# A change to a kernel

A Trainium2 kernel in raw Bass. Each change is traced through the code before it is run; then its result is given, and at the end why.

## The inputs

From the reference program:

~~~python
D_MODEL = 1024
BATCH = 1
SEQ = 256
DEPTH = 2
DEC_BATCH = 1
DEC_SEQ = 1024
PAST_LEN = 512
GRID_W = 64
DN_DK = 128
DN_DV = 128
DN_HEADS = (D_MODEL // 2) // DN_DV
DN_WIDTH = DN_HEADS * DN_DV
DN_CHUNK = 64
CONV_W = 3
SC_GROUPS = 4
SC_WIDTH = D_MODEL // 4
FO_GROUPS = 4
FO_GROUP_W = (D_MODEL // 4) // FO_GROUPS
FO_WIDTH = FO_GROUPS * FO_GROUP_W
D_MIX = DN_WIDTH + SC_WIDTH + FO_WIDTH
IN_SPLITS = (3 * DN_WIDTH, DN_WIDTH, DN_HEADS, DN_HEADS, DN_HEADS, DN_HEADS,
             SC_WIDTH, SC_WIDTH, SC_WIDTH, FO_WIDTH)
D_IN = sum(IN_SPLITS)
N_EXPERTS = 16
EC_CAPACITY = 2
D_EXPERT = 1024
N_MOD = 6
RMS_EPS = 1e-6
POS_BASE = 10000.0
kernel_name = 'hybrid_deltanet_conv_fourier_ec_diffusion_step'
_drawn_inputs = setup_inputs
def setup_inputs(seed: int = 0) -> dict:
    key = jax.random.key(seed)
    ks = jax.random.split(key, 24)
    f32 = jnp.float32
    nrm = lambda k, shape, s: jax.random.normal(k, shape, f32) * s
    dt = jnp.exp(jax.random.uniform(ks[11], (DEPTH, 2, DN_HEADS), f32,
                                    minval=math.log(1e-3), maxval=math.log(1e-1)))
    return {
        'x_prompt': nrm(ks[0], (BATCH, SEQ, D_MODEL), 1.0),
        'x_sample': nrm(ks[1], (DEC_BATCH, DEC_SEQ, D_MODEL), 1.0),
        'state_delta': nrm(ks[2], (DEC_BATCH, DEPTH, 2, DN_HEADS, DN_DK, DN_DV), DN_DK ** -0.5),
        'c': nrm(ks[3], (DEC_BATCH, D_MODEL), 1.0),
        'c_ctx': nrm(ks[4], (D_MODEL,), 1.0),
        'w_ada': nrm(ks[5], (DEPTH, D_MODEL, N_MOD * D_MODEL), 0.5 * D_MODEL ** -0.5),
        'b_ada': nrm(ks[6], (DEPTH, N_MOD * D_MODEL), 0.02),
        'norm1_w': 1.0 + nrm(ks[7], (DEPTH, D_MODEL), 0.02),
        'norm2_w': 1.0 + nrm(ks[8], (DEPTH, D_MODEL), 0.02),
        'w_in': nrm(ks[9], (DEPTH, D_MODEL, D_IN), D_MODEL ** -0.5),
        'dn_conv_w': nrm(ks[10], (DEPTH, CONV_W, 3 * DN_WIDTH), CONV_W ** -0.5),
        'dn_a_log': jnp.log(jax.random.uniform(ks[12], (DEPTH, 2, DN_HEADS), f32, minval=1.0, maxval=16.0)),
        'dn_dt_bias': jnp.log(jnp.expm1(dt)),
        'dn_norm_w': 1.0 + nrm(ks[13], (DEPTH, DN_DV), 0.02),
        'sc_conv_w': nrm(ks[14], (DEPTH, CONV_W, SC_WIDTH), CONV_W ** -0.5),
        'w_out': nrm(ks[15], (DEPTH, D_MIX, D_MODEL), D_MIX ** -0.5),
        'w_router': nrm(ks[16], (DEPTH, D_MODEL, N_EXPERTS), D_MODEL ** -0.5),
        'w_gate': nrm(ks[17], (DEPTH, N_EXPERTS, D_MODEL, D_EXPERT), D_MODEL ** -0.5),
        'w_up': nrm(ks[18], (DEPTH, N_EXPERTS, D_MODEL, D_EXPERT), D_MODEL ** -0.5),
        'w_down': nrm(ks[19], (DEPTH, N_EXPERTS, D_EXPERT, D_MODEL), D_EXPERT ** -0.5),
        'final_norm_w': 1.0 + nrm(ks[20], (D_MODEL,), 0.02),
    }
def setup_inputs(seed=0):
    import zlib
    import numpy as np
    out = dict(_drawn_inputs(seed))
    spreads = {}
    factors = {'state_delta': 5.7, 'norm2_w': 6.567, 'dn_norm_w': 8.0, 'final_norm_w': 2.945}
    for name, (base, spread) in spreads.items():
        noise = np.random.default_rng([zlib.crc32(name.encode()), seed]).standard_normal(out[name].shape)
        drawn = base * np.exp(spread * noise) if base else spread * noise
        out[name] = jnp.asarray(drawn.astype(out[name].dtype))
    for name, factor in factors.items():
        out[name] = (out[name] * factor).astype(out[name].dtype)
    return out
~~~

## The kernel

This version passes the check below. Parts that the changes do not touch are left out, as marked.

~~~python
from contextlib import ExitStack
import concourse.bass as bass
from concourse import mybir
F32 = mybir.dt.float32
BF16 = mybir.dt.bfloat16
U32 = mybir.dt.uint32
I32 = mybir.dt.int32
ALU = mybir.AluOpType
ACT = mybir.ActivationFunctionType
AX = mybir.AxisListType
ds = bass.ds
P = 128
D = 1024
KT = D // P
DEPTH = 2
LAT, CTX = 1024, 256
LT, CT = LAT // P, CTX // P
T = LT + CT
N = T * P
# ... lines 20 to 23 left out
EXPERTS = 16
CAPL, CAPC = 2 * LAT // EXPERTS, 2 * CTX // EXPERTS
CAP = CAPL + CAPC
LEVELS = [1, 2, 4, 8, 16, 32, 64]
EPS = 1e-6
BANK = 512
R_ADA, R_N1, R_N2, R_DNC, R_SCC, R_DNN = 0, 48, 56, 64, 100, 106
ROWS = 107
SH1, SC1, G1, SH2, SC2, G2 = 0, 8, 16, 24, 32, 40
Q_G, Q_NB, Q_B, Q_GC, Q_EG, Q_KEND, Q_END, Q_GL = range(8)
# ... lines 34 to 45 stand in the diff
        def sem(name):
            return ctx.enter_context(nc.semaphore(name))
        ring = sb("ring", [P, 6 * 4096])
        hT = ring[:, 0:KT * N].rearrange("p (k n) -> p k n", k=KT)
        yT = ring[:, KT * N:2 * KT * N]
        hw = ring[:, 2 * KT * N:].rearrange("p (j k c) -> p j k c", j=4, k=KT)
        area = sb("area", [P, 19200])
# ... lines 53 to 56 left out
        def pair(at):
            return area[:, at:at + 2560].rearrange("p (d c n) -> p d c n", d=2, n=P)
# ... lines 59 to 65 stand in the diff
            view = pair_of[:, 0, a:b, :]
            return bass.AP(view.tensor, view.offset, [view.ap[0], (2 * s, (b - a) * P // (2 * s)), (N + s, 2), (1, s)])
        def blocks(ap, s):
            return ap.rearrange("p c n -> p (c n)").rearrange("p (a h n) -> p a h n", h=2, n=s)
        spare = [area[:, at:at + N] for at in range(6400, 16640, N)]
        oo = area[:, 8960:10240].rearrange("p (c n) -> p c n", n=P)
        chain = sb("chain", [P, 4, 4, P])
        cst = sb("cst", [P, NCONST])
        ident, ones, triF, triB, strictF, strictB = (cst[:, P * i:P * i + P] for i in range(6))
# ... lines 75 to 78 left out
        eps_col = cst[:, P * 17:P * 17 + 1]
        qscale_col = cst[:, P * 17 + 1:P * 17 + 2]
        middle_col = cst[:, P * 17 + 2:P * 17 + 3]
        LM = sb("LM", [P, T, P])
# ... lines 83 to 88 left out
        A1 = sb("A1", [P, KT, 2])
        A2 = sb("A2", [P, KT, 2])
# ... lines 91 to 99 stand in the diff
        def ada_buffers(region):
            cut = region.rearrange("p (i k c) -> p i k c", i=5, k=KT)
            return [cut[:, 0], cut[:, 1]], cut[:, 2], cut[:, 3:5].rearrange("p i k c -> p (i k) c")
        ada_w = yT[:, 4 * N:4 * N + 4096].rearrange("p (k c) -> p k c", k=KT)
        ada_rows = yT[:, 4 * N + 4096:8 * N].rearrange("p (g c) -> p g c", g=2)
# ... lines 105 to 107 left out
                                               for i in range(4))
        hs = sb("hs", [P, 8, 2, T])
# ... lines 110 to 116 stand in the diff
        curi = sb("curi", [P, 2, 2], U32)
        xt = [area[:, 1024 * i:1024 * i + 1024] for i in range(2)]
# ... lines 119 to 146 left out
        QUARTERS, QW = P // CAPC, D // (P // CAPC)
# ... lines 148 to 153 left out
        ps = ctx.enter_context(nc.psum_tensor("ps", [P, 8 * BANK], F32))
        PAB = [ps[:, 0:N], ps[:, 4 * BANK:4 * BANK + N]]
        GATE_TILES = [b // P for a, b in SPANS]
        GATE_ROWS = ps[:, 7 * BANK:8 * BANK]
        FILL = [ps[:, 3 * BANK:4 * BANK], ps[:, 7 * BANK:8 * BANK]]
# ... lines 159 to 163 left out
        def chunks(ap):
            return ap.rearrange("p (c n) -> p c n", n=P)
        def spread(col, n):
            return col.unsqueeze(len(col.shape)).to_broadcast(list(col.shape) + [n])
        def over(mat, n):
            return mat.unsqueeze(1).to_broadcast([P, n, P])
        local = []
        def lsem(name):
            s = sem(name)
            local.append(s)
            return s
        stored = lsem("stored")
        dve_step, pool_step = lsem("dve_step"), lsem("pool_step")
        shared = [lsem(f"phase_count{i}") for i in range(28)]
        (consts_in, pos_in, cond_ps, cond_ready, ada0_ps, row_pos_ps, pos_added, vectors_ps,
         vectors_ready, mod_rows_ready, mod_cols_ps) = shared[0:11]
        ada0_in, cond_zero = shared[11:15], shared[15]
        (gate_weights_in, xn_ready, x_squares, xnT_ps, hT_dve, hT_act, inv_ms, inv_rms, gate_rows_ps, gate_rows_sb) = (
# ... lines 182 to 189 stand in the diff
         h2_act, x2_squares, x2_inv_ms, x2_inv_rms, logits_exp, logits_max, mix_added, lists_ready,
         first_token_set, diag2_ready, g2_ps, logit_rows_ps, logit_rows_sb) = shared[0:20] + shared[22:24]
        x2_in = shared[20:22]
        (norm_w_in, y_squares, y_inv_ms, y_inv_rms, y_ready) = shared[0:5]
        hs_ready, hcw_ready, conv0 = (lsem(x) for x in (
            "hs_ready", "hcw_ready", "conv0"))
        ada_in = [lsem("ada_in0"), lsem("ada_in1")]
        ada_rows_sb, ada_rows_ps, ada_ps = lsem("ada_rows_sb"), lsem("ada_rows_ps"), lsem("ada_ps")
        ks_ps, vprime, vnew_ps, vnew_sb, upd_ps, o_half, o_done = (lsem(x) for x in (
            "ks_ps", "vprime", "vnew_ps", "vnew_sb", "upd_ps", "o_half", "o_done"))
# ... lines 200 to 212 stand in the diff
        ring_landed = [sem(f"ring_landed{i}") for i in range(6)]
        ring_free = [sem(f"ring_free{i}") for i in range(6)]
        epoch = []
        for b in range(2):
            e = {n: sem(f"{n}{b}") for n in (
# ... lines 218 to 223 left out
        ep_arrive = [sem(f"ep_arrive{b}") for b in range(2)]
        ep_go = [{x: sem(f"ep_go_{x}{b}") for x in ("pe", "act", "dve")} for b in range(2)]
        scattered = [sem("scattered_lat"), sem("scattered_ctx")]
# ... lines 227 to 245 left out
        def aff_tile(t):
            j, at = (t, 0) if t < 4 else (t - 4, 32) if t < LT else (t - LT, 64)
# ... lines 248 to 264 left out
        def meet(eng, who):
            eng.drain().then_inc(arrive, 1)
            eng.wait_ge(go[who], 1)
            eng.sem_clear(go[who])
# ... lines 269 to 295 left out
        ys_t = y_sample[0].rearrange("(t p) d -> t p d", p=P)
# ... lines 297 to 303 stand in the diff
            def load_ring(slot, e):
# ... lines 305 to 309 left out
            def take(s):
                sp.wait_ge(s, 1)
                sp.sem_clear(s)
# ... lines 313 to 348 left out
            for l in range(DEPTH):
# ... lines 350 to 359 left out
                if l == 0:
                    sp.wait_ge(cond_zero, 2)
                    first_weights()
                    for t in range(LT):
                        sp.wait_ge(pos_added, 2 * (t + 1))
                        sp.dma_start(xres_t[t], x0[t]).then_inc(x_kept, 16)
                    sp.dma_start(xres[LAT:N, :], x_prompt[0]).then_inc(x_kept, 16)
# ... lines 367 to 372 left out
                meet(sp, "sp")
                def head(h, following):
                    for s in range(2):
                        sp.dma_start(chain[:, s, 0], sd[ds(l * 8 + h + 4 * s, 1)].rearrange("a k v -> (a k) v")
# ... lines 377 to 382 stand in the diff
                    take(hw_free[0])
# ... lines 384 to 386 left out
                    sp.wait_ge(x_kept, 16 * (LT + 1))
                    sp.wait_ge(state_ready, 4 * CT)
# ... lines 389 to 465 left out
        def _(pe):
            mm = nc.tensor.matmul
            def transposes(dst, src, n=P):
                return nc.tensor.transpose(dst, src, ident[0:src.shape[0], 0:src.shape[0]])
# ... lines 470 to 498 left out
            def project(j, dst, part=range(KT)):
                for k in part:
                    for a, b in SPANS:
                        last = mm(dst[:, a:b], hw[:, j, k, :], hT[:, k, a:b], start=(k == 0), stop=(k == KT - 1))
                return last
            for l in range(DEPTH):
# ... lines 505 to 510 left out
                for t in range(T + 1):
                    if t < T:
                        pe.wait_ge(xn_ready, t + 1)
                        for k in range(KT):
                            if t >= 2 and t % 2 == 0 and k % 4 == 0:
                                pe.wait_ge((hT_act, hT_dve)[k // 4], 2 * t)
                            at = 2 * P * k + P * (t % 2)
# ... lines 518 to 534 left out
                    elif t > GATE_TILES[0]:
                        first_q(0, 2)
# ... lines 537 to 542 stand in the diff
                       start=True, stop=True)
                meet(pe, "pe")
                with nc.Fori(0, HEADS, engines=(mybir.EngineType.PE,), hint_back_edge=True) as h:
                    def ada_products(g):
                        pe.wait_ge(ada_in[g], 16)
                        for k in range(KT):
                            q = k % 4
# ... lines 550 to 575 stand in the diff
                        for _ in range(min(n, len(z_steps))):
                            k, half = z_steps.pop(0)
                            a, b = SPANS[half]
                            last = mm(FILL[half], hw[:, 3, k, :], hT[:, k, a:b], start=(k == 0), stop=(k == KT - 1))
# ... lines 580 to 598 stand in the diff
                                      start=True, stop=True)
                        last.then_inc(gram_ps, 1)
                    z_fill(4)
                    for g, (a, b) in enumerate(SETS):
                        pe.wait_ge(decayed, g + 1)
# ... lines 604 to 607 left out
                    pe.wait_ge(silu_done, 3)
                    for g, (a, b) in enumerate(SETS):
                        for cc in range(a, b):
                            last = transposes(chunks(BACK[g])[:, cc - a], chunks(v_silu)[:, cc])
                        last.then_inc(vtok_ps, 1)
# ... lines 613 to 675 left out
                    pe.wait_ge(fill_out, 3)
                    pe.wait_ge(qk_masked, 2)
# ... lines 678 to 684 stand in the diff
                                pe.wait_ge(state_ready, PREV[n] + 1)
                            elif x == 3:
# ... lines 687 to 695 left out
                        if step == 0:
                            pe.wait_ge(ada_rows_sb, 2)
                            pe.wait_ge(u_merged, 3 * len(LEVELS))
# ... lines 699 to 714 left out
                    for m in range(8):
                        last = transposes(chunks(FILL[m // 4])[:, m % 4], ada_rows[:, m // 4, P * (m % 4):P * (m % 4) + P])
                    last.then_inc(ada_ps, 1)
# ... lines 718 to 729 stand in the diff
                    for j in range(4):
                        n = 4 * t + j
# ... lines 732 to 778 left out
                for t in range(2):
# ... lines 780 to 788 left out
                    at = rest * BANK
# ... lines 790 to 799 left out
                def mix_part(i, half, ks):
                    at = (2 * (i % 2) + half) * BANK
# ... lines 802 to 869 left out
                def gather_T(b):
                    E = epoch[b]
# ... lines 872 to 885 left out
                with nc.Fori(0, EXPERTS // 2, engines=(mybir.EngineType.PE,), hint_back_edge=True) as i:
                    for b in range(2):
                        E = epoch[b]
                        pe.wait_ge(E["xe_sb"], 10)
                        for m in range(KT):
# ... lines 891 to 896 left out
                            for i in range(2):
                                at = (4 + m % 2) * BANK + CAP * i
# ... lines 899 to 911 left out
                        for half in range(2):
                            arrived(4 + half)
                            at = (6 + half) * BANK
# ... lines 915 to 918 left out
                        for k in range(KT):
                            for j in range(QUARTERS):
                                at = QW * (j % 2)
# ... lines 922 to 933 left out
        def _(act):
# ... lines 935 to 963 left out
            for l in range(DEPTH):
                for t in range(T + 1):
# ... lines 966 to 973 left out
                    if t >= 2 and t % 2 == 0:
                        u, s = t - 2, int(t - 2 >= LT)
                        act.wait_ge(xnT_ps, u + 2)
                        for k in range(4):
                            f(hT[:, k, P * u:P * u + 2 * P], ps[:, 2 * P * k:2 * P * k + 2 * P], ACT.Identity,
                              scale=A1[:, k, s:s + 1], bias=mod[:, SH1 + k, s:s + 1]).then_inc(hT_act, 1)
# ... lines 980 to 988 left out
                f(gs[:, Q_B], gate[:, 0:8], ACT.Exp, scale=-1.0).then_inc(gate_exp, 1)
                f(alog[:, 0, :], alog[:, 0, :], ACT.Exp).then_inc(gate_exp, 1)
                act.wait_ge(gate_abs, 1)
                f(gate_gc, gate_gc, ACT.Exp, scale=-1.0).then_inc(gate_log, 1)
                act.wait_ge(gate_abs, 2)
                f(gate_gl, gate_eg, ACT.Ln).then_inc(gate_log, 1)
                def squares(finished):
                    for n, cc in finished:
                        act.wait_ge(o_done, n + 1)
                        f(PP[:, cc], oo[:, cc], ACT.Square, accum_out=small[:, cc:cc + 1]).then_inc(o_sq, 1)
                with act.Fori(0, HEADS) as h:
                    def silu(j):
                        act.wait_ge(conv_done, j + 1)
                        dst = (kq[:, :, 1], kq[:, :, 0], chunks(v_silu))[j]
# ... lines 1003 to 1012 stand in the diff
                                act.wait_ge(gate_sums, 2)
# ... lines 1014 to 1024 stand in the diff
                                act.wait_ge(x_kept, 16 * (LT + 1))
                        f(spare[j], PAB[1 - j % 2], ACT.Copy, scale=hcw[:, 3 + j:4 + j]).then_inc(conv0, 1)
# ... lines 1027 to 1039 stand in the diff
                            last = f(vtok[:, cc], chunks(BACK[g])[:, cc - a], ACT.Copy, scale=key_norm[:, cc:cc + 1])
                        last.then_inc(vtok_ready, 1)
                    for i in range(6):
                        for g, (a, b) in enumerate(SETS):
                            act.wait_ge(prod_ps, 3 * i + g + 1)
                            f(PP[:, a:b], chunks(PROD[g])[:, 0:b - a], ACT.Copy).then_inc(prod_sb, 1)
                        for g, (a, b) in enumerate(SETS[0:3 if i < 5 else 0]):
                            act.wait_ge(back_ps, 3 * i + g + 1)
                            f(RS[:, a:b], chunks(BACK[g])[:, 0:b - a], ACT.Copy).then_inc(back_sb, 1)
                        if i == 0:
                            act.wait_ge(fill_ps, 1)
                            for half in range(2):
                                f(zT[:, 512 * half:512 * half + 512], FILL[half], ACT.Silu).then_inc(z_out, 1)
# ... lines 1053 to 1076 left out
                    f(small[:, 20:20 + T], small[:, 10:10 + T], ACT.Sqrt).then_inc(o_rms, 1)
                    meet(act, "act")
                for t in range(2):
# ... lines 1080 to 1085 stand in the diff
                    act.wait_ge(branch_ps, 4 * t + 3)
                    act.sem_inc(hw_free[1], 1)
                    f(spare[4 + t], PAB[0], ACT.Copy).then_inc(branch_act, 1)
                for n in range(4):
# ... lines 1090 to 1096 left out
                    else:
                        f(YF(t)[:, 0:HT], dst.rearrange("p (c n) -> p c n", n=256), ACT.Copy).then_inc(channel_dft_sb, 1)
# ... lines 1099 to 1109 left out
                for i in range(T):
# ... lines 1111 to 1127 left out
                    for k in range(KT if s else 4):
                        f(h2T[i % 2][:, k, :], ps[:, 4 * BANK + P * k:4 * BANK + P * k + P], ACT.Identity,
                          scale=A2[:, k, s:s + 1], bias=mod[:, SH2 + k, s:s + 1]).then_inc(h2_act, 1)
# ... lines 1131 to 1140 left out
                def modulate(b):
                    E = epoch[b]
                    act.wait_ge(E["xe_ps"], 1)
                    for k in range(4):
                        f(xeT[b][:, k, 0:CAPL], ps[:, P * k:P * k + P], ACT.Identity, scale=A2[:, k, 0:1],
                          bias=mod[:, SH2 + k, 0:1]).then_inc(E["xe_sb"], 1)
                modulate(0)
                with act.Fori(0, EXPERTS // 2):
                    for b in range(2):
                        E = epoch[b]
# ... lines 1151 to 1172 left out
        def _(dve):
# ... lines 1174 to 1209 left out
            for l in range(DEPTH):
# ... lines 1211 to 1259 left out
                with dve.Fori(0, HEADS) as h:
                    step.reset()
                    v.memset(chain[:, 2:4, 0], 0.0).then_inc(ctx_zero, 1)
                    v.tensor_copy(hs[:, 0:2].rearrange("p q d t -> p (q d) t"), gs[:, 0:2].rearrange(
                        "p q (d h) t -> p (q d) (h t)", d=2)[:, :, ds(h * T, T)]).then_inc(hs_ready, 1)
# ... lines 1265 to 1270 stand in the diff
                            ins = v.scalar_tensor_tensor(out=dst[:, lo + 1:hi], in0=src[:, lo:hi - 1],
                                                         scalar=hcw[:, j:j + 1], in1=dst[:, lo + 1:hi],
                                                         op0=ALU.mult, op1=ALU.add)
                        step(ins)
                        for lo, hi in SEGS:
                            ins = v.scalar_tensor_tensor(out=dst[:, lo:hi - 1], in0=src[:, lo + 1:hi],
                                                         scalar=hcw[:, 6 + j:7 + j], in1=dst[:, lo:hi - 1],
# ... lines 1278 to 1298 stand in the diff
                        v.tensor_tensor(MT[:, a:b], src[:, :, 0], LM[:, a:b], ALU.mult)
                        v.tensor_tensor(QK[:, 0, a:b], src[:, :, 1], DM[:, a:b], ALU.mult).then_inc(decayed, 1)
                    def merge_u(i, s, g, a, b):
# ... lines 1302 to 1304 left out
                        v.copy_predicated(both_ways(U, a, b, s), over(partner[i], b - a),
                                          blocks(chunks(PROD[g])[:, 0:b - a], s)).then_inc(u_merged, 1)
                    def merge_d(i, s, g, a, b):
# ... lines 1308 to 1310 left out
                        v.copy_predicated(both_ways(DD, a, b, s), over(partner[i], b - a),
                                          blocks(chunks(BACK[g])[:, 0:b - a], s)).then_inc(d_merged, 1)
# ... lines 1313 to 1340 left out
                    for stp, live in SCAN:
# ... lines 1342 to 1355 left out
                        for n, x, cc in live:
                            dve.wait_ge(upd_ps, n + 1)
                            v.scalar_tensor_tensor(out=chain[:, x, 0], in0=chain[:, x, 0],
                                                   scalar=hs[:, Q_GL, x % 2, cc:cc + 1], in1=XB(x)[:, P:2 * P],
                                                   op0=ALU.mult, op1=ALU.add).then_inc(state_ready, 1)
                            dve.wait_ge(o_half, n + 1)
# ... lines 1362 to 1368 stand in the diff
                    v.tensor_tensor(oo, oo, spread(small[:, 20:20 + T], P), ALU.mult).then_inc(o_normed, 1)
                    dve.wait_ge(ada_ps, 1)
                    for g in range(2):
                        step(v.tensor_reduce(ada_cols[:, 4 * g:4 * g + 4], FILL[g].rearrange(
# ... lines 1373 to 1516 left out
                def modulate(b):
                    E = epoch[b]
# ... lines 1519 to 1530 left out
                with dve.Fori(0, EXPERTS // 2) as i:
                    for b in range(2):
                        E = epoch[b]
                        for m in range(KT):
                            dve.wait_ge(E["gate_sb"], m + 1)
                            at = (4 + m % 2) * BANK + CAP
# ... lines 1537 to 1567 left out
        def _(pool):
            g = nc.gpsimd
            def ada_tile(buf, prod, sums, at, done, done0, chain_sem, n0):
# ... lines 1571 to 1576 left out
                for s in range(2):
# ... lines 1578 to 1580 left out
                    g.tensor_tensor(sums[:, at + s, :], prod[:, 0], prod[:, 1], ALU.add).then_inc(done, 1)
                    pool.wait_ge(done, done0 + s + 1)
                return n
            for l in range(DEPTH):
# ... lines 1585 to 1602 stand in the diff
                    g.tensor_tensor(QK[:, 1], QK[:, 0], over(triB, T), ALU.mult).then_inc(qk_masked, 1)
                    pool.wait_ge(qk_masked, 1)
                    g.tensor_tensor(QK[:, 0], QK[:, 0], over(triF, T), ALU.mult).then_inc(qk_masked, 1)
# ... lines 1606 to 1616 left out
                def gather(b, e):
                    E = epoch[b]
# ... lines 1619 to 1632 left out
                with pool.Fori(0, EXPERTS // 2) as i:
                    for b in range(2):
                        E, O = epoch[b], epoch[1 - b]
# ... lines 1636 to 1672 left out
def _constants():
# ... lines 1674 to 1676 left out
    parts = [row == col, np.ones((P, P)), row <= col, row >= col, row > col, row < col]
    beside = (row // 2 == col // 2) & (row != col)
    parts += [beside & (col % 2 == 0), beside & (col % 2 == 1), beside & ((col % 4 == 0) | (col % 4 == 3))]
    parts += [(row // (2 * s) == col // (2 * s)) & (row // s != col // s) for s in LEVELS[1:]]
    ang = 2 * np.pi * np.outer(i % 64, i % 64) / 64
# ... lines 1682 to 1687 stand in the diff
        ang = 2 * np.pi * (np.outer(np.arange(n), np.arange(n)) % n) / n
        return (np.stack([np.cos(ang), -np.sin(ang)]) / np.sqrt(n * 64)).astype(np.float32)
    quarter = D // 4
    omega = 10000.0 ** (-np.arange(quarter, dtype=np.float64) / quarter)
    def pos(n):
        a = np.arange(n)[:, None] * omega
        return np.concatenate([np.sin(a), np.cos(a)], axis=1).astype(np.float32)
# ... lines 1695 to 1715 left out
~~~

## The check

Each version is built for the chip and then run in the instruction-level simulator with its race detector on. The run must end, and the outputs must be finite and agree with the reference within bounds. A version can fail by a data race, a semaphore race, a deadlock, NaN or inf, wrong values, a read of memory that it has not written, or a refusal by the build. The simulator fills memory that was never written with NaN and refuses most reads of bytes that still belong to an earlier tile. The race detector takes semaphore waits and drains, with what follows from them, as order. Queue order serves between TensorE's matmuls and transposes, except in the row-tile case below; on another engine it does not order a compute instruction's write after an earlier compute instruction's read, whatever the distance. It also counts as data races, when nothing orders them, two engines on one PSUM bank and 32-partition quadrant, reads included; two matmuls from different row tiles of one tiling mode into one bank and quadrant; and two Pool instructions in which different Q7 cores both read or both write the same 16 partitions, the cores being counted from each operand's start partition. A wait on an engine's compute instruction covers its earlier compute instructions. Most reads of SBUF or PSUM bytes last written under another tensor's name are refused, padding included.

## Change 1, to the kernel above

~~~diff
--- before.py
+++ after.py
@@ -34,12 +34,13 @@
 SPANS = [(0, 512), (512, 1024), (1024, 1280)]
 GROUPS = [(0, 4), (4, 8), (8, 10)]
 SEGS = [(0, LAT), (LAT, N)]
-NCONST = 128 * (6 + 3 + len(LEVELS) - 1 + 2) + 3 + EXPERTS
+NCONST = 128 * (6 + 3 + len(LEVELS) - 1 + 2) + 3 + 48 + EXPERTS
 def trunk(nc, x_prompt, x_sample, state_delta, c, c_ctx, w_ada, b_ada, norm1_w, norm2_w, w_in, dn_conv_w,
           dn_a_log, dn_dt_bias, dn_norm_w, sc_conv_w, w_out, w_router, w_gate, w_up, w_down, final_norm_w,
           consts, dft_lat, dft_ctx, pos_row, pos_col, row_select, y_prompt, y_sample, new_state):
     xres = nc.dram_tensor("xres", (N, D), F32, kind="Internal").ap()
     xnorm = nc.dram_tensor("xnorm", (N, D), F32, kind="Internal").ap()
+    cumulated = nc.dram_tensor("cumulated", (2, T, P), F32, kind="Internal").ap()
     with ExitStack() as ctx:
         def sb(name, shape, dt=F32):
             return ctx.enter_context(nc.sbuf_tensor(name, shape, dt))
@@ -59,7 +60,7 @@
         U = area[:, 6400:8960].rearrange("p (d c n) -> p d c n", d=2, n=P)
         DD = area[:, 8960:11520].rearrange("p (d c n) -> p d c n", d=2, n=P)
         DM, MT, RS, PP = (area[:, at:at + N].rearrange("p (c n) -> p c n", n=P) for at in (11520, 12800, 14080, 15360))
-        LL, GT, QK = pair(11520), pair(16640), pair(16640)
+        GB, QK = pair(16640), pair(16640)
         D2, U2 = RS, PP
         v_silu = area[:, 2560:3840]
         def both_ways(pair_of, a, b, s):
@@ -91,9 +92,11 @@
         g1b = sb("g1b", [P, 2, D])
         crow = g1b[0:16, 0, 0:P]
         modrow = g1b[:].rearrange("p s d -> p (s d)")
+        cum_rows = g1b[0:32 + T, 1, 0:P]
         w48 = sb("w48", [P, KT, 48])
         w16, wr = w48[:, :, 0:32], w48[:, :, 16:48]
         quarter_sum = cst[:, NCONST - EXPERTS:NCONST]
+        query_rows, key_rows = (cst[:, at:at + 32] for at in (P * 17 + 3, P * 17 + 19))
         gate_rows = LM[:].rearrange("p c n -> p (c n)")
         logit_rows = area[:, 16256:16384]
         alog = sb("alog", [P, 2, 8])
@@ -110,7 +113,7 @@
         key_norm, key_scale = hs[:, Q_B, 0], hs[:, Q_B, 1]
         hcw = sb("hcw", [P, 16])
         small = sb("small", [P, 64])
-        key_log, query_floor = small[:, 40:40 + T], small[:, 50:50 + T]
+        key_square, query_floor = small[:, 40:52], small[:, 52:64]
         tw = sb("tw", [P, 2, 17])
         ix = sb("ix", [P, 2, 17], U32)
         cur = sb("cur", [P, 2, 2])
@@ -182,8 +185,8 @@
             shared[16:24] + shared[26:28])
         row_pos_sb, mod_ready = lsem("row_pos_sb"), lsem("mod_ready")
         (states_in, o_ms, o_rms, o_normed, oT_ps, conv_done, kv_ps, qk_squares, square_sums_ps, key_scaled,
-         vtok_ps, silu_done, key_log_ready, key_norms_ready, vtok_ready, state_ready, floor_ready, tri_gates,
-         betas_ready, exponent_ps, decay_ready, gram_ps, decayed, u_ready, d_ready, qk_masked) = shared[0:26]
+         vtok_ps, silu_done, key_square_ready, key_norm_ready, vtok_ready, state_ready, floor_ready, exponents_ready,
+         betas_ready, key_scale_ready, decay_ready, gram_ps, decayed, u_ready, d_ready, qk_masked) = shared[0:26]
         (tables_in, w_out_in, branch_ps, channel_dft_ps, position_dft_ps, g1_ps, branch_act,
          channel_dft_sb, middle_tap, g1_ready, sine_ready, branch_dve, diag_ready, halves_folded) = shared[0:14]
         (mix_ps, x2T_ps, logits_ps, aff_rows_ps, lists_ps, mix_gated, x2_normed, aff_ready, h2_dve,
@@ -200,13 +203,16 @@
         gate_exp, gate_abs, gate_log, gate_dve, gate_sum_ps, gate_sums, gate_exps, o_sq, fill_ps = (lsem(x) for x in (
             "gate_exp", "gate_abs", "gate_log", "gate_dve", "gate_sum_ps", "gate_sums", "gate_exps", "o_sq", "fill_ps"))
         fill_out, z_out, ctx_zero = lsem("fill_out"), lsem("z_out"), lsem("ctx_zero")
+        cum_rows_out, cum_rows_sb, cum_kept, cum_in = (lsem(x) for x in (
+            "cum_rows_out", "cum_rows_sb", "cum_kept", "cum_in"))
+        square_rows_ps, square_rows_sb = lsem("square_rows_ps"), lsem("square_rows_sb")
         mt_ps, lm_ready, u_ps, u_merged, d_merged, back_ps, back_sb, prod_ps, prod_sb = (lsem(x) for x in (
             "mt_ps", "lm_ready", "u_ps", "u_merged", "d_merged", "back_ps", "back_sb", "prod_ps", "prod_sb"))
         pairs_set, u2_ready, d2_ready = lsem("pairs_set"), lsem("u2_ready"), lsem("d2_ready")
         tile_in = [lsem(f"tile_in{t}") for t in range(T)]
         tile_out = [lsem(f"tile_out{i}") for i in range(4)]
         rows_in = lsem("rows_in")
-        arrive, x_kept = sem("arrive"), sem("x_kept")
+        arrive, x_kept, next_q_ps = sem("arrive"), sem("x_kept"), sem("next_q_ps")
         go = {x: sem(f"go_{x}") for x in ("pe", "act", "dve", "sp")}
         hw_landed, hw_free = [sem("hw_landed"), sem("hz_landed")], [sem("hw_free"), sem("hz_free")]
         ada_landed, ada_free = sem("ada_landed"), sem("ada_free")
@@ -297,7 +303,10 @@
         gate = ps[:, 7 * BANK:7 * BANK + 16 * T].rearrange("p (t j) -> p j t", j=16)
         gate_cum = FILL[1][:, 256:256 + 2 * T].rearrange("p (d t) -> p d t", d=2)
         gate_total = FILL[1][:, 256 + 2 * T:256 + 4 * T].rearrange("p (d t) -> p d t", d=2)
-        square_sums = FILL[1][:, 256 + 4 * T:256 + 6 * T].rearrange("p (j t) -> p j t", j=2)
+        cum_rows_ps = FILL[0][0:32 + T, 0:P]
+        SQUARE_SPANS = [(3 * P * j, min(3 * P * j + 3 * P, N)) for j in range(4)]
+        square_rows = area[:, 12800:12800 + 3 * P]
+        square_turned = FILL[0][:, 0:3 * P].rearrange("p (r j x) -> p x j r", j=4, x=32)
         block = ctx.enter_context(nc.Block())
         @block.sync
         def _(sp):
@@ -377,6 +386,12 @@
                                      ).then_inc(states_in, 16)
                     for g in range(2):
                         if g:
+                            sp.wait_ge(cum_rows_sb, 1)
+                            for d in range(2):
+                                sp.dma_start(cumulated[d], cum_rows[32 * d:32 * d + T]).then_inc(cum_kept, 16)
+                            sp.wait_ge(cum_kept, 32)
+                            sp.dma_start(GB.rearrange("p d c n -> p (d c n)"), cumulated.rearrange(
+                                "(a d) c n -> a (d c n)", a=1).to_broadcast([P, 2 * N])).then_inc(cum_in, 16)
                             sp.wait_ge(ada_rows_ps, 1)
                         sp.dma_start(ada_w, w_ada[ds(l, 1), :, ds(h * (8 * P) + (16 + 4 * g) * P, 4 * P)].rearrange(
                             "a (k p) c -> p (a k) c", p=P)).then_inc(ada_in[g], 16)
@@ -537,6 +552,7 @@
                     if t == T - 1:
                         first_q(1, KT)
                 first_q(2, KT)
+                pe.sem_inc(next_q_ps, 1)
                 pe.wait_ge(gate_rows_sb, 3)
                 for u in range(T):
                     mm(ps[:, 7 * BANK + 16 * u:7 * BANK + 16 * u + 16], gate_rows[:, P * u:P * u + P], quarter_sum,
@@ -550,26 +566,34 @@
                             last = mm(FILL[0][32 * q:32 * q + 32, :], cond32[:, k, :], ada_w[:, k, :],
                                       start=(k < 4), stop=(k >= 4))
                         last.then_inc(ada_rows_ps, 1)
-                    for j in (1, 2):
-                        if j == 2:
-                            ada_products(0)
-                            pe.wait_ge(conv_done, 1)
-                        last = project(j, PAB[1 - j % 2], range(4))
-                        if j == 2:
-                            pe.wait_ge(gate_exps, 3)
-                            pe.wait_ge(qk_squares, 2)
-                            for q in range(2):
-                                for cc in range(T):
-                                    last = mm(square_sums[:, q, cc:cc + 1], chunks(spare[4 + q])[:, cc], ones[:, 0:1],
-                                              start=True, stop=True)
-                            last.then_inc(square_sums_ps, 1)
-                        last = project(j, PAB[1 - j % 2], range(4, KT))
-                        last.then_inc(kv_ps, 1)
-                        if j == 1:
-                            pe.wait_ge(hs_ready, 1)
-                            mm(gate_cum[:, 0], triF, hs[:, Q_G, 0], start=True, stop=True)
-                            mm(gate_cum[:, 1], triB, hs[:, Q_G, 1], start=True, stop=True)
-                            mm(gate_total, ones, hs[:, Q_G], start=True, stop=True).then_inc(gate_sum_ps, 1)
+                    last = project(1, PAB[0], range(4))
+                    pe.wait_ge(hs_ready, 1)
+                    for d in range(2):
+                        last = mm(cum_rows_ps[32 * d:32 * d + T], hs[:, Q_G, d], (triF, triB)[d], start=True, stop=True)
+                    last.then_inc(cum_rows_out, 1)
+                    mm(gate_cum[:, 0], triF, hs[:, Q_G, 0], start=True, stop=True)
+                    mm(gate_cum[:, 1], triB, hs[:, Q_G, 1], start=True, stop=True)
+                    mm(gate_total, ones, hs[:, Q_G], start=True, stop=True).then_inc(gate_sum_ps, 1)
+                    last = project(1, PAB[0], range(4, KT))
+                    last.then_inc(kv_ps, 1)
+                    pe.wait_ge(cum_rows_sb, 1)
+                    ada_products(0)
+                    pe.wait_ge(conv_done, 1)
+                    last = project(2, PAB[1], range(3))
+                    pe.wait_ge(ada_rows_sb, 1)
+                    pe.wait_ge(qk_squares, 2)
+                    for q, selector in ((4, query_rows), (5, key_rows)):
+                        for j, (a, b) in enumerate(SQUARE_SPANS):
+                            last = mm(FILL[0][32 * j:32 * j + 32, 0:b - a], selector, spare[q][:, a:b],
+                                      start=(q == 4), stop=(q == 5))
+                    last.then_inc(square_rows_ps, 1)
+                    last = project(2, PAB[1], range(3, 4))
+                    pe.wait_ge(square_rows_sb, 1)
+                    for r in range(3):
+                        last = transposes(FILL[0][:, P * r:P * r + P], square_rows[:, P * r:P * r + P])
+                    last.then_inc(square_sums_ps, 1)
+                    last = project(2, PAB[1], range(4, KT))
+                    last.then_inc(kv_ps, 1)
                     head_weights(1)
                     z_steps = [(k, half) for k in range(KT) for half in range(2)]
                     def z_fill(n):
@@ -580,19 +604,13 @@
                         if not z_steps:
                             last.then_inc(fill_ps, 1)
                     pe.wait_ge(conv_done, 2)
-                    pe.wait_ge(tri_gates, 2)
-                    for a, b in SPANS:
-                        for d in range(2):
-                            last = mm(PAB[0][:, a:b], (strictF, strictB)[d],
-                                      GT[:, d].rearrange("p c n -> p (c n)")[:, a:b], start=(d == 0), stop=(d == 1))
-                    last.then_inc(exponent_ps, 1)
-                    pe.wait_ge(ada_rows_sb, 1)
-                    pe.wait_ge(key_log_ready, 1)
-                    z_fill(3)
                     pe.wait_ge(silu_done, 2)
-                    pe.wait_ge(decay_ready, 1)
+                    pe.wait_ge(floor_ready, 1)
+                    pe.wait_ge(key_square_ready, 1)
+                    pe.wait_ge(gate_exps, 3)
                     for g, (a, b) in enumerate(SETS):
                         if g == 2:
+                            z_fill(3)
                             pe.wait_ge(conv_done, 3)
                         for cc in range(a, b):
                             last = mm(GRAM[g][:, 256 * (cc - a):256 * (cc - a) + 256], kq[:, cc, 0], kq[:, cc],
@@ -678,7 +696,7 @@
                     pe.wait_ge(ctx_zero, 1)
                     def next_q(k, span):
                         a, b = SPANS[span]
-                        mm(PAB[1][:, a:b], hw[:, 0, k, :], hT[:, k, a:b], start=(k == 0), stop=(k == KT - 1))
+                        return mm(PAB[1][:, a:b], hw[:, 0, k, :], hT[:, k, a:b], start=(k == 0), stop=(k == KT - 1))
                     for step, live in SCAN:
                         for n, x, cc in live:
                             if step:
@@ -718,12 +736,15 @@
                     for cc in range(T):
                         last = transposes(chunks(PAB[0])[:, cc], oo[:, cc])
                     last.then_inc(oT_ps, 1)
-                    for k in range(KT - 3, KT):
+                    next_q(KT - 3, 1).then_inc(arrive, 1)
+                    for k in range(KT - 2, KT):
                         next_q(k, 1)
                     for k in range(LT - CT, KT):
                         next_q(k, 0)
-                        next_q(k, 2)
-                    meet(pe, "pe")
+                        last = next_q(k, 2)
+                    last.then_inc(next_q_ps, 1)
+                    pe.wait_ge(go["pe"], 1)
+                    pe.sem_clear(go["pe"])
                 for t in range(2):
                     if t:
                         head_weights(0)
@@ -1003,10 +1024,14 @@
                         f(dst, chunks(spare[j]), ACT.Silu).then_inc(silu_done, 1)
                         if j < 2:
                             act.wait_ge(silu_done, j + 1)
+                            if j == 1:
+                                act.wait_ge(betas_ready, 1)
                             f(chunks(spare[4 + j]), kq[:, :, 1 - j], ACT.Square).then_inc(qk_squares, 1)
                     for j in range(3):
                         if j == 0:
                             act.wait_ge(hcw_ready, 1)
+                            act.wait_ge(next_q_ps, 1)
+                            act.sem_clear(next_q_ps)
                         else:
                             silu(j - 1)
                             if j == 2:
@@ -1014,11 +1039,12 @@
                                 f(hs[:, Q_EG], hs[:, Q_GC], ACT.Exp).then_inc(gate_exps, 1)
                                 f(hs[:, Q_END], hs[:, Q_END], ACT.Exp).then_inc(gate_exps, 1)
                                 f(hs[:, Q_GL], gate_total, ACT.Exp).then_inc(gate_exps, 1)
-                                act.wait_ge(floor_ready, 1)
-                                f(key_log, square_sums[:, 1], ACT.Ln, bias=eps_col).then_inc(key_log_ready, 1)
-                                act.wait_ge(key_log_ready, 1)
-                                f(key_norm, key_log, ACT.Exp, scale=0.5).then_inc(key_norms_ready, 1)
-                                f(key_scale, key_log, ACT.Exp, scale=-1.0).then_inc(key_norms_ready, 1)
+                                act.wait_ge(square_rows_ps, 1)
+                                f(square_rows, FILL[0][:, 0:3 * P], ACT.Copy).then_inc(square_rows_sb, 1)
+                                act.wait_ge(exponents_ready, 3)
+                                f(DM, GB[:, 0], ACT.Exp).then_inc(decay_ready, 1)
+                                act.wait_ge(key_square_ready, 1)
+                                f(key_norm, key_square[:, 0:T], ACT.Sqrt).then_inc(key_norm_ready, 1)
                             act.wait_ge(kv_ps, j)
                             if j == 2:
                                 act.sem_inc(hw_free[0], 1)
@@ -1027,13 +1053,11 @@
                         if j == 1:
                             act.wait_ge(ada_rows_ps, 1)
                             f(ada_rows[:, 0], FILL[0], ACT.Copy).then_inc(ada_rows_sb, 1)
-                    act.wait_ge(exponent_ps, 1)
-                    f(DM, chunks(PAB[0]), ACT.Exp).then_inc(decay_ready, 1)
                     silu(2)
                     for g, (a, b) in enumerate(SETS):
                         act.wait_ge(mt_ps, g + 1)
                         f(LM[:, a:b], chunks(PROD[g])[:, 0:b - a], ACT.Copy).then_inc(lm_ready, 1)
-                    act.wait_ge(key_norms_ready, 1)
+                    act.wait_ge(key_norm_ready, 1)
                     for g, (a, b) in enumerate(SETS):
                         act.wait_ge(vtok_ps, g + 1)
                         for cc in range(a, b):
@@ -1080,6 +1104,9 @@
                     if t:
                         act.wait_ge(branch_ps, 4 * t)
                         act.wait_ge(branch_dve, 2)
+                    else:
+                        act.wait_ge(next_q_ps, 1)
+                        act.sem_clear(next_q_ps)
                     f(spare[0], PAB[1], ACT.Copy).then_inc(branch_act, 1)
                     act.wait_ge(branch_dve, 2 * t + 1)
                     f(spare[2], spare[1], ACT.Copy, scale=cols[:, R_SCC + 2 + t:R_SCC + 3 + t]).then_inc(middle_tap, 1)
@@ -1265,6 +1292,13 @@
                     v.tensor_copy(hcw[:, 0:9], cols[:, ds(h + R_DNC, 33)][:, 0:33:4]).then_inc(hcw_ready, 1)
                     dve.wait_ge(hcw_ready, 1)
                     for j in range(3):
+                        if j == 1:
+                            dve.wait_ge(cum_rows_out, 1)
+                            v.tensor_copy(cum_rows, cum_rows_ps).then_inc(cum_rows_sb, 1)
+                            dve.wait_ge(gate_sum_ps, 1)
+                            v.tensor_copy(hs[:, Q_GC], gate_cum).then_inc(gate_sums, 1)
+                            dve.wait_ge(gate_sums, 1)
+                            v.tensor_tensor(hs[:, Q_END], gate_total, hs[:, Q_GC], ALU.subtract).then_inc(gate_sums, 1)
                         dve.wait_ge(conv0, j + 1)
                         src, dst = PAB[1 - j % 2], spare[j]
                         for lo, hi in SEGS:
@@ -1278,21 +1312,24 @@
                                                          op0=ALU.mult, op1=ALU.add)
                         ins.then_inc(conv_done, 1)
                         if j == 1:
-                            dve.wait_ge(gate_sum_ps, 1)
-                            v.tensor_copy(hs[:, Q_GC], gate_cum).then_inc(gate_sums, 1)
-                            dve.wait_ge(gate_sums, 1)
-                            v.tensor_tensor(hs[:, Q_END], gate_total, hs[:, Q_GC], ALU.subtract).then_inc(gate_sums, 1)
+                            dve.wait_ge(exponents_ready, 2)
+                            v.tensor_tensor(GB[:, 0], GB[:, 0], GB[:, 1], ALU.min).then_inc(exponents_ready, 1)
+                            dve.wait_ge(betas_ready, 1)
+                            dve.wait_ge(decay_ready, 1)
+                            step(v.tensor_tensor(LM[:], LM[:], DM, ALU.mult))
                             dve.wait_ge(square_sums_ps, 1)
-                            v.tensor_scalar(query_floor, square_sums[:, 0], EPS, EPS * P, ALU.add, ALU.mult
-                                            ).then_inc(floor_ready, 1)
-                            dve.wait_ge(key_norms_ready, 2)
+                            v.tensor_scalar(key_square.rearrange("p (j r) -> p j r", j=4), square_turned[:, 0], EPS, None,
+                                            ALU.add).then_inc(key_square_ready, 1)
+                            dve.wait_ge(key_square_ready, 1)
+                            v.reciprocal(key_scale, key_square[:, 0:T]).then_inc(key_scale_ready, 1)
+                            v.tensor_scalar(query_floor.rearrange("p (j r) -> p j r", j=4), square_turned[:, 16], EPS, EPS * P,
+                                            ALU.add, ALU.mult).then_inc(floor_ready, 1)
+                            dve.wait_ge(key_scale_ready, 1)
+                            step(v.tensor_tensor(LM[:], LM[:], spread(key_scale, P), ALU.mult))
                             v.tensor_tensor(hs[:, Q_NB], hs[:, Q_NB], key_scale.unsqueeze(1).to_broadcast([P, 2, T]), ALU.mult
                                             ).then_inc(key_scaled, 1)
                             dve.wait_ge(key_scaled, 1)
                             v.tensor_tensor(hs[:, Q_KEND], hs[:, Q_END], hs[:, Q_NB], ALU.mult).then_inc(key_scaled, 1)
-                    dve.wait_ge(betas_ready, 1)
-                    dve.wait_ge(decay_ready, 1)
-                    step(v.tensor_tensor(LM[:], LM[:], DM, ALU.mult))
                     for g, (a, b) in enumerate(SETS):
                         dve.wait_ge(gram_ps, g + 1)
                         src = GRAM[g][:, 0:256 * (b - a)].rearrange("p (c j n) -> p c j n", j=2, n=P)
@@ -1362,7 +1399,7 @@
                             v.tensor_tensor(oo[:, cc], XB(x)[:, 0:P], oo[:, cc], ALU.add).then_inc(o_done, 1)
                     dve.wait_ge(o_done, NSCAN)
                     dve.wait_ge(o_sq, T)
-                    step(v.scalar_tensor_tensor(out=small[:, 10:10 + T], in0=small[:, 0:T], scalar=1.0 / P, in1=query_floor,
+                    step(v.scalar_tensor_tensor(out=small[:, 10:10 + T], in0=small[:, 0:T], scalar=1.0 / P, in1=query_floor[:, 0:T],
                                                 op0=ALU.mult, op1=ALU.add))
                     v.reciprocal(small[:, 10:10 + T], small[:, 10:10 + T]).then_inc(o_ms, 1)
                     dve.wait_ge(o_rms, 1)
@@ -1585,18 +1622,18 @@
                 meet_pool(pool)
                 with pool.Fori(0, HEADS):
                     pool.wait_ge(hs_ready, 1)
-                    for d in range(2):
-                        g.tensor_tensor(GT[:, d], over((triF, triB)[d], T), spread(hs[:, Q_G, d], P), ALU.mult
-                                        ).then_inc(tri_gates, 1)
                     for pairs in (D2, U2):
                         g.tensor_copy(pairs, over(ident, T)).then_inc(pairs_set, 1)
-                    pool.wait_ge(silu_done, 2)
-                    g.tensor_copy(U.rearrange("p d c n -> p (d c) n"), over(ident, 2 * T)).then_inc(u_ready, 1)
-                    pool.wait_ge(key_scaled, 1)
                     g.tensor_tensor(LM[:], over(strictB, T), spread(hs[:, Q_NB, 0], P), ALU.mult).then_inc(pool_step, 1)
                     g.tensor_tensor(MT, over(strictF, T), spread(hs[:, Q_NB, 1], P), ALU.mult).then_inc(pool_step, 1)
                     pool.wait_ge(pool_step, 2)
                     g.tensor_tensor(LM[:], LM[:], MT, ALU.add).then_inc(betas_ready, 1)
+                    pool.wait_ge(cum_in, 16)
+                    pool.wait_ge(gate_sums, 1)
+                    for d in range(2):
+                        g.tensor_tensor(GB[:, d], GB[:, d], spread(hs[:, Q_GC, d], P), ALU.subtract).then_inc(exponents_ready, 1)
+                    pool.wait_ge(silu_done, 2)
+                    g.tensor_copy(U.rearrange("p d c n -> p (d c) n"), over(ident, 2 * T)).then_inc(u_ready, 1)
                     pool.wait_ge(silu_done, 3)
                     g.tensor_copy(DD.rearrange("p d c n -> p (d c) n"), over(ident, 2 * T)).then_inc(d_ready, 1)
                     pool.wait_ge(u_merged, 3 * 3)
@@ -1682,6 +1719,7 @@
     same = row // 64 == col // 64
     parts += [np.cos(ang) * same, np.sin(ang) * same]
     parts += [np.full((P, 1), EPS), np.full((P, 1), -0.5 * np.log(P)), (-1.0) ** row / np.sqrt(LAT * 64)]
+    parts += [np.zeros((P, 16)), np.ones((P, 16)), np.zeros((P, 16))]
     parts += [row % 32 == np.arange(EXPERTS)[None, :]]
     consts = np.concatenate([p.astype(np.float32) for p in parts], axis=1)
     def dft(n):
~~~

### Trace

1. The diff, in order.
- NCONST grows by 48 columns. DRAM `cumulated` (2,10,128) is new. `GB` shares area 16640:19200 with `QK`; `LL` and `GT` go.
- `cum_rows` is g1b[0:42,1,0:128]. `query_rows`/`key_rows` are views of `cst`. `key_square` and `query_floor` are `small` 40:52 and 52:64.
- Semaphores: shared slots are renamed, six local ones and the non-local `next_q_ps` are added.
- PSUM and area views: `cum_rows_ps` and `square_turned` in bank 3, `square_rows` at area 12800:13184.
- SP: `cum_rows` to DRAM, then a broadcast into `GB`.
- PE: early signal for q, reordered projections, cumulative rows, squares, transposes, no exponent matmuls, z_fill moved, arrival before the last q matmuls.
- ACT: new waits, `square_rows` copy, Exp from `GB`, Sqrt.
- DVE: gate sums moved, min, reciprocal, LM scaling. Pool: betas early, subtraction in `GB`. Constants: 48 columns.

2. Constants. There are 6+3+6+2 = 17 blocks, then 3 columns, then zeros16, ones16, zeros16, then 16 for `quarter_sum`: 2176+3+48+16 = NCONST. `query_rows` at 2179 is zeros then ones; `key_rows` at 2195 is ones then zeros. `quarter_sum` still takes the last 16. The columns agree.

3. Squares. Spans are (0,384), (384,768), (768,1152), (1152,1280). Quadrant j gets `start=(q == 4)` first, then q=5 adds. The Trainium skill's PSUM page clears written bits per bank and quadrant, so four groups in four quadrants do not disturb each other. Rows 32j..32j+15 hold the key sums and 32j+16..32j+31 the query sums. Transpose r sends row 32j+x to column 128r+32j+x, which is `square_turned[:, x, j, r]`. Chunk 3j+r lands in slot 3j+r: chunk 0 from j=0,r=0; chunk 5 from j=1,r=2; chunk 9 from j=3,r=0.

4. Are unwritten bytes read? Quadrant 3, columns 128:384, gets no square product. `ada_products(0)` wrote all 512 columns in all four quadrants before it, so they are finite leftovers, landing only in slots 10 and 11. Consumers use `0:T`. For `cum_rows_ps`, partitions 10..31 are copied without a product; the xnT transposes at `2 * P * k + P * (t % 2)` for k=6,7 filled bank 3 on 128 partitions. Written bytes in both cases.

5. Bank 3 order. Cumulative matmuls, DVE copy increments `cum_rows_sb`, PE waits on it before `ada_products(0)`. ACT copies after `ada_rows_ps`; PE waits `ada_rows_sb` 1 before the squares. ACT copies after `square_rows_ps`; PE waits `square_rows_sb` before transposing. DVE reads after `square_sums_ps`; the first z product follows `floor_ready` and `key_square_ready`, both covering the reads. No two engines are left loose on the bank.

6. Bank 7. DVE copies `gate_cum` after `gate_sum_ps`, then subtracts from `gate_total` (`gate_sums` 2), and ACT's Exp of `gate_total` follows `gate_sums` 2. z products wait `gate_exps` 3. This closes.

7. Exponent values. `cum_rows[32d+t, n]` = sum G[k,t]·tri[k,n] = gate_cum[n,d,t]. After subtraction, `GB[p,0]` is F[n]−F[p] and `GB[p,1]` is B[n]−B[p]. The old product summed p<k<=n forward and n<=k<p backward: F[n]−F[p] for n>p, B[n]−B[p] for n<p. With decays at or below zero, the other direction is at or above zero, so min picks the right one; on n=p it is 0 up to rounding. The lines forming the sign of `Q_G` are left out; its use as `Exp` of a cumulative decay fits.

8. `GB` traffic. Two DMAs raise `cum_kept` to 32 and SP waits the full count before the broadcast. The DMA page says only full completion orders dependent DMAs, and that holds here. Pool waits `cum_in` 16 and `gate_sums` 1. DVE waits `exponents_ready` 2, raises it to 3, ACT waits 3. Can 2 be met otherwise? DVE's own increment follows that wait, so no. `QK[:, 0]` overwrites `GB` after `decay_ready`; Pool's `QK[:, 1]` follows DVE's products. The next head's write of `cumulated` follows the meet that Pool joins after `cum_in`.

9. Area overlaps. MT (12800) is also spare[5]. Pool writes and reads MT before `betas_ready`; ACT waits `betas_ready` before Square into spare[5]. `square_rows` overwrites it after `square_rows_ps`, when PE has read both. DM (spare[4]) is written by ACT after the same wait. DVE's MT writes follow `square_sums_ps`. U over spare[0:2] still follows `silu_done` 2.

10. Scaling. LM now has unscaled NB, multiplied by DM and by `key_scale` per partition, the same product as before. DVE changes `Q_NB` after `betas_ready`, so Pool has read it. `Q_KEND` needs the Exp of `Q_END`; the removed `key_norms_ready` carried that. DVE's `decay_ready` wait is on a later ACT instruction, so it covers the three gate exps. `key_scale` and `key_square` each have their own wait before use.

11. Deadlock question. DVE j=1 needs `cum_rows_out`: PE gives it after four k of projection 1 and `hs_ready`. ACT silu(1) needs conv_done 2 and `betas_ready`; Pool gives betas before waiting `cum_in`. ACT then needs `square_rows_ps`: PE needs conv_done 1, ada_rows_sb 1, qk_squares 2, all already issued. ACT `exponents_ready` 3 needs Pool, which needs SP, which needs only `cum_rows_sb`. DVE needs decay 1, then `square_sums_ps`, which PE gives after ACT's copy. ACT's `key_square_ready` follows. PE then gives kv_ps 2. No cycle.

12. The early arrival. `next_q(KT - 3, 1).then_inc(arrive, 1)` comes after all local waits; the remaining matmuls touch `PAB[1]`, `hw[:, 0]`, `hT` and `next_q_ps`, which is not in `local`. TensorE matmuls complete in order by the Trainium skill's TensorE page, so earlier ones are done at arrival. Head 0: `pe.sem_inc` gives 1, and the full meet with its drain covers the q matmuls. Middle head: ACT waits 1, clears, and reads `PAB[1]`; PE's next increment is behind `conv_done`, which descends from that ACT read. Last head: ACT waits and clears at t=0 of the branches. Layer 1's `sem_inc` follows later meets. In the heads, DVE's convolutions read `PAB[1]` only after `conv0`. Next `hw` load waits on kv_ps of the next head.

13. GRAM lost the `decay_ready` wait. PAB[0] is now free of an ACT exponent read, and `conv_done` 2 covers its last readers; `conv_done` 3 covers PAB[1] before g=2.

14. Legality: the cumulative outputs start at partitions 0 and 32, Pool has no PSUM operand, each DVE op has at most one PSUM tensor. Growth is 192 bytes in SBUF; the total cannot be formed. Any other uses of `g1b` and `small` 60:64 during heads would stand in left-out lines.

15. Forecast: no printed line fails. The riskiest new access is ACT's read of `PAB[1]` while PE runs beyond the meet; `act.wait_ge(next_q_ps, 1)` closes it. A pass is expected, with some doubt left by the unseen lines.

Verdict before the run: it passes the check (chance of passing: 77 in 100).

### Result

The version passed the check. It also gave the right result on a Trainium2 chip.

## Why change 1 passed

A near version failed with a data race:

~~~text
PsumBankConflict: PSUM bank conflict (core 0): DVE READ(ps) and the earlier PE WRITE(ps) both use PSUM bank 7, partitions 0-31, and nothing orders them: the earlier instruction is PE instruction #214 and engine DVE is only synchronized with PE instructions through #211.
Prior Instruction I-964 :  PE Matmult out=[dt.float32@ps_set+3860:[[4096, 128], [1, 20]]] in=[dt.float32@hs_set:[[160, 128], [1, 20]], dt.float32@cst_set+128:[[2243, 128], [1, 128]]] start_tensor_calc=True stop_tensor_calc=True tile_size=(128, 128) tile_position=(0, 0)  update:S[gate_sum_ps]++1
[cut]
~~~

From that version to this one:

~~~diff
--- before.py
+++ after.py
@@ -304,5 +304,5 @@
         gate_cum = FILL[1][:, 256:256 + 2 * T].rearrange("p (d t) -> p d t", d=2)
         gate_total = FILL[1][:, 256 + 2 * T:256 + 4 * T].rearrange("p (d t) -> p d t", d=2)
-        cum_rows_ps = FILL[1][0:32 + T, 0:P]
+        cum_rows_ps = FILL[0][0:32 + T, 0:P]
         SQUARE_SPANS = [(3 * P * j, min(3 * P * j + 3 * P, N)) for j in range(4)]
         square_rows = area[:, 12800:12800 + 3 * P]
@@ -577,4 +577,5 @@
                     last = project(1, PAB[0], range(4, KT))
                     last.then_inc(kv_ps, 1)
+                    pe.wait_ge(cum_rows_sb, 1)
                     ada_products(0)
                     pe.wait_ge(conv_done, 1)
~~~

The easiest place to break is the new `cum_rows_ps` read. PE writes the cumulative rows, signals `cum_rows_out`, and goes straight on to the `gate_cum` and `gate_total` matmuls in bank 7, while DVE runs `v.tensor_copy(cum_rows, cum_rows_ps)`. Nothing orders that copy against those matmuls.

The line `cum_rows_ps = FILL[0][0:32 + T, 0:P]` puts the rows in bank 3, and `project(1, PAB[0], range(4, KT))` stays in banks 0 to 2, so the overlap is harmless. Bank 3 is next written by `ada_products(0)`, and `pe.wait_ge(cum_rows_sb, 1)` holds PE until the copy has finished.

The near version used `FILL[1]`, bank 7. Its message names a DVE read of bank 7 and the PE matmul at `ps_set+3860`, which is 3584 + 256 + 20, the 20 columns of `gate_total`. DVE was synchronized only through PE #211, and the matmul is #214. The two sides use different columns but one bank and quadrant. The message applies that rule, and the Trainium skill's PSUM page states it too: two engines on one bank and quadrant collide, even at disjoint columns. Moving the rows without the added wait would leave `ada_products(0)` unordered with the copy (not run).

The trace in hindsight. The forecast was right. Step 5 decided it: it followed bank 3 from the cumulative matmuls through the DVE copy and `cum_rows_sb` to `ada_products(0)`. Step 6 closed bank 7, though neither step remarked that the choice of bank keeps the copy apart from the gate matmuls. Step 4 relied on a transpose whose own line is left out, step 7 on unseen lines for the sign of `Q_G`, step 8 on Pool's unseen meeting, and step 13 on the unprinted `GRAM` and `SETS`. The pass settles for the checked run the doubts of step 14 about `g1b` and `small` 60:64; the correct chip result agrees.

To carry over. When an engine copies a new PSUM result while TensorE carries on, list every matmul issued between the producer's signal and the wait on the copy, and compare banks and quadrants, not columns.
